# A change to a kernel

A Trainium2 kernel in Tile. Each change is traced through the code before it is run; then its result is given, and at the end why.

## The inputs

From the reference program:

~~~python
D_MODEL = 1024
BATCH = 1
SEQ = 1024
DEPTH = 2
N_MIXERS = 2
N_LRU_LAYERS = (DEPTH + N_MIXERS - 1) // N_MIXERS
N_RWKV_LAYERS = DEPTH // N_MIXERS
D_RNN = 1280
LRU_BLOCKS = 10
LRU_BLOCK = D_RNN // LRU_BLOCKS
CONV_WIDTH = 4
LRU_C = 8.0
LRU_MIN_RAD = 0.9
LRU_MAX_RAD = 0.999
RW_HEAD = 64
RW_HEADS = D_MODEL // RW_HEAD
LORA_DECAY = 64
LORA_AAA = 64
LORA_MV = 32
LORA_GATE = 160
N_SHIFT_MIX = 6
RW_GN_EPS = 64e-5
D_FF = ((8 * D_MODEL // 3 + 255) // 256) * 256
D_PLE = 256
RMS_EPS = 1e-6
kernel_name = "hawk_rwkv7_interleaved_trunk"
_first_inputs = setup_inputs
_narrow_inputs = setup_inputs
~~~

The reference program's inputs, by name, type and shape:

~~~text
x: float32 [1, 1024, 1024]
p: float32 [2, 1, 1024, 256]
norm_mix: float32 [2, 1024]
norm_ffn: float32 [2, 1024]
norm_ple: float32 [2, 1024]
norm_final: float32 [1024]
lru_w_in: float32 [1, 1024, 2560]
lru_b_in: float32 [1, 2560]
lru_conv_w: float32 [1, 4, 1280]
lru_conv_b: float32 [1, 1280]
lru_w_gate_a: float32 [1, 10, 128, 128]
lru_b_gate_a: float32 [1, 1280]
lru_w_gate_x: float32 [1, 10, 128, 128]
lru_b_gate_x: float32 [1, 1280]
lru_lambda: float32 [1, 1280]
lru_w_out: float32 [1, 1280, 1024]
lru_b_out: float32 [1, 1024]
rw_mu: float32 [1, 6, 1024]
rw_w_rkv: float32 [1, 3, 1024, 1024]
rw_w_o: float32 [1, 1024, 1024]
rw_w0: float32 [1, 1024]
rw_w1: float32 [1, 1024, 64]
rw_w2: float32 [1, 64, 1024]
rw_a0: float32 [1, 1024]
rw_a1: float32 [1, 1024, 64]
rw_a2: float32 [1, 64, 1024]
rw_v0: float32 [0, 1024]
rw_v1: float32 [0, 1024, 32]
rw_v2: float32 [0, 32, 1024]
rw_g1: float32 [1, 1024, 160]
rw_g2: float32 [1, 160, 1024]
rw_k_k: float32 [1, 1024]
rw_k_a: float32 [1, 1024]
rw_r_k: float32 [1, 16, 64]
rw_ln_w: float32 [1, 1024]
rw_ln_b: float32 [1, 1024]
ffn_w_in: float32 [2, 1024, 5632]
ffn_w_out: float32 [2, 2816, 1024]
ple_w_proj: float32 [2, 256, 1024]
ple_w_gate: float32 [2, 1024, 1024]
~~~

## The kernel

This version passes the check below. Parts that the changes do not touch are left out, as marked.

~~~python
import math
from contextlib import ExitStack, nullcontext
import concourse.bass as bass
import concourse.tile as tile
from concourse import mybir
from concourse._compat import with_exitstack
F32 = mybir.dt.float32
F32R = mybir.dt.float32r
AF = mybir.ActivationFunctionType
ALU = mybir.AluOpType
PSUM = bass.MemoryType.PSUM
T = 1024
TH = 512
D = 1024
KD = 8
NR = 10
NF = 22
EPS = 1e-6
GN_EPS = 64e-5
NC = TH // 64
# ... lines 21 to 47 left out
class Kern:
    def __init__(self, ctx, tc, A):
        self.tc, self.nc, self.A = tc, tc.nc, A
        nc = self.nc
        def pool(name, **kw):
            return ctx.enter_context(tc.tile_pool(name=name, bufs=1, **kw))
# ... lines 54 to 56 left out
        self.rp = pool("rp")
        self.xp = pool("xp")
        self.tp = pool("tp")
        self.hp = pool("hp")
        self.pp = pool("pp", space=PSUM)
        self.ep = self.pe = None
# ... lines 63 to 68 left out
        self.items = []
        self.rn = [None, None]
# ... lines 71 to 82 left out
        self.xn = [None, None]
# ... lines 84 to 93 left out
    def mm(self, out, lhsT, rhs, start=True, stop=True):
# ... lines 95 to 99 left out
    def ready(self, st):
        lat, bank, cond = st.need
        return (cond is None or cond()) and max(lat, self.bank_free[self.bank_n % BANKS] if bank else 0.0)
    def tick(self, wait=False):
        while self.streams and (wait or self.clock >= self.hold):
            ran = False
            for st in [*self.streams]:
                t = self.ready(st)
                if t is not False and t <= self.clock:
                    self.step(st)
# ... lines 110 to 112 left out
    def step(self, st):
        try:
            lat, bank, cond = next(st.gen)
            st.need = (self.clock + lat * self.slack, bank, cond)
            self.hold = self.clock + self.gap
        except StopIteration:
            self.streams.remove(st)
# ... lines 120 to 122 left out
    def until(self, cond):
        self.tick(True)
        while not cond():
            ts = [t for t in map(self.ready, self.streams) if t is not False]
            self.clock = max(self.clock, min(ts))
            self.tick(True)
    def pause(self, lat):
        if self.streams:
            end = self.clock + lat
            while self.clock < end and self.streams:
                self.tick(True)
                ts = [t for t in map(self.ready, self.streams) if t is not False]
                self.clock = min([end] + [t for t in ts if t > self.clock])
# ... lines 136 to 141 left out
    def sigmoid(self, out, x, bias=None, nbias=None):
        nc = self.nc
        if not self.region:
            nc.scalar.activation(out, x, AF.Sigmoid, **({} if bias is None else {"bias": bias}))
        else:
            nc.scalar.activation(out, x, AF.Exp, scale=-1.0, **({} if nbias is None else {"bias": nbias}))
            nc.scalar.activation(out, out, AF.Ln, bias=self.ones[: out.shape[0], 0:1])
            nc.scalar.activation(out, out, AF.Exp, scale=-1.0)
    def t2(self, nm, dt=F32):
        if nm in XN and self.region:
            return self.sp.tile([128, TH], dt, tag="x", name=nm, bufs=BX)
        return self.tp.tile([128, TH], dt, tag="t", name=nm, bufs=BT)
    def te(self, nm):
        return self.ep.tile([128, TH], F32, tag="t", name=nm, bufs=6)
    def ps(self, nm):
        if self.pe is not None:
            self.npe += 1
            if self.npe % 8 % 3:
                return self.pe.tile([128, TH], F32, tag="mm", name=nm, bufs=5)
        return self.pp.tile([128, TH], F32, tag="mm", name=nm, bufs=3)
# ... lines 162 to 168 stand in the diff
            if n >= bufs:
                return self.ep.tile(shape, dt, tag=tag, name=tag, bufs=more)
        return self.rp.tile(shape, dt, tag=tag, name=tag, bufs=bufs)
    def load_w(self, src, n, scale=None):
        nc = self.nc
        rows = src.shape[0]
# ... lines 175 to 181 stand in the diff
                    f, s = scale
                    i = f.shape[2]
                    rv = raw.rearrange("p (k i c) -> p k i c", i=i, c=s)
# ... lines 185 to 191 stand in the diff
                    nc.gpsimd.tensor_sub(hl[:rows, 1, :w], raw[:rows, :w], hl[:rows, 0, :w].bitcast(F32))
                else:
                    nc.gpsimd.tensor_scalar(hl[:rows, 0, :w], raw[:rows, :w], 1.0, 0.0, ALU.mult, ALU.add)
                    nc.vector.tensor_sub(hl[:rows, 1, :w], raw[:rows, :w], hl[:rows, 0, :w].bitcast(F32))
            hls.append(hl)
        return lambda i, a, b: hls[a // 512][:, i, a % 512 : a % 512 + b - a]
    def mm3(self, *products):
        n = max(len(p) for _, p in products)
        cut = (0, n) if len(products) == 1 else (0, 4, n) if n > 4 else (0, n - 1, n)
        for a, b in zip(cut, cut[1:]):
            for ps, pairs in products:
                for i in range(a, min(b, len(pairs))):
                    wh, wl, xh, xl = pairs[i] if not callable(pairs[i]) else pairs[i]()
                    self.mm(ps, wh, xh, i == 0, False)
                    self.tick()
                    self.mm(ps, wh, xl, False, False)
                    self.tick()
                    self.mm(ps, wl, xh, False, i == len(pairs) - 1)
                    self.tick()
                    if i % 4 == 3 and self.items:
                        self.items.pop(0)()
# ... lines 213 to 215 left out
    def halves(self, src, scale, xs, t, rows=128):
        w, m = {}, 512 // rows
        def pair(k):
            def f():
                c, a = k // m, k % m * rows
                if a == 0:
                    s = scale and (scale[0][:, c * m : c * m + m], scale[1])
                    w[c] = self.load_w(src[:, c * 512 : c * 512 + 512], 512, s)
                return (w[c](0, a, a + rows), w[c](1, a, a + rows), *xs(k, t))
            return f
        return [pair(k) for k in range(KD)]
    def wx(self, w, nk, xs, t):
        return [(w(0, k * 128, k * 128 + 128), w(1, k * 128, k * 128 + 128), *xs(k, t)) for k in range(nk)]
    def split(self, hi, lo, src, pool=False):
        nc = self.nc
        with self.aux():
            nc.scalar.copy(hi, src)
            (nc.gpsimd if pool else nc.vector).tensor_sub(lo, src, hi.bitcast(F32))
    def sq_add(self, k, t, first, pool=False):
        nc = self.nc
        if first:
            self.acc[t] = (self.ep if t and self.ep is not None else self.np).tile([128, TH], F32, tag="acc", name="acc", bufs=1)
            nc.scalar.activation(self.acc[t], self.h(k, t), AF.Square)
        else:
            sq = self.te("sq") if pool else self.t2("sq")
            nc.scalar.activation(sq, self.h(k, t), AF.Square)
            (nc.gpsimd if pool else nc.vector).tensor_add(self.acc[t], self.acc[t], sq)
    def rstd(self, t, r=None):
        nc = self.nc
        if not self.region:
            self.ln_exp()
        ps = self.ps("nps")
        if r is None:
            self.pause(PN)
        self.mm(ps, self.ones, self.acc[t])
        r = self.t2("rstd") if r is None else r
        nc.scalar.activation(r, ps, AF.Ln, bias=self.eps[:, 0:1], scale=1.0 / D)
        nc.scalar.activation(r, r, AF.Exp, scale=-0.5)
        return r
    def scaled(self, dst, k, t, gname, gi, r):
        self.nc.vector.scalar_tensor_tensor(dst, self.h(k, t), self.v(gname, gi + k), r, ALU.mult, ALU.mult)
    def norm_xn(self, t, gname, gi, keep=False, pool=()):
        r = self.rstd(t)
        self.rn[t] = None
        ext = "xb" if self.ep is not None and t == 1 else None
        self.xn[t] = [self.xq("xn", ext) for _ in range(4)]
        for k in range(KD):
            x = self.t2("xn")
            self.scaled(x, k, t, gname, gi, r)
            if keep:
# ... lines 266 to 271 stand in the diff
            self.raw = []
        if k % 2 == 0:
            self.raw.append(self.xq("raw"))
        hi, lo = self.raw[k // 2][:, 0, k % 2, :], self.raw[k // 2][:, 1, k % 2, :]
        with self.aux():
            nc.scalar.activation(hi, self.h(k, t), AF.Copy, scale=self.v(gname, gi + k))
            nc.vector.scalar_tensor_tensor(lo, self.h(k, t), self.v(gname, gi + k), hi.bitcast(F32), ALU.mult, ALU.subtract)
        if k == KD - 1:
            self.xn[t] = self.raw
    def raw_norm(self, t, keep=True):
        def norm():
            self.rn[t] = self.rstd(t, self.acc[t] if keep else self.t2("rstd"))
        self.items = [lambda: None, norm]
    def settle(self):
        while self.items:
            self.items.pop(0)()
    def xs(self, k, t):
        q = self.xn[t][k // 2]
        return q[:, 0, k % 2, :], q[:, 1, k % 2, :]
    def order(self, n, tail, ts):
        if len(ts) == 1:
            return [(i, ts[0]) for i in range(n)]
# ... lines 294 to 299 left out
    def out_proj(self, wload, nk, hid, ts, bias=None, last=False, nxt=None, raw=None):
        nc = self.nc
        ws = {}
        for nts in self.lead(self.order(KD, 4 if last else 0, ts), LEAD_O):
            qs = []
            for n, t in nts:
                if n not in ws:
                    ws[n] = wload(n)
                qs.append((self.ps("ops"), self.wx(ws[n], nk, hid, t)))
            self.mm3(*qs)
            self.flush()
            for (n, t), (ps, _) in zip(nts, qs):
                hs = self.h(n, t)
                with self.aux():
                    if bias is not None:
                        nc.vector.scalar_tensor_tensor(hs, ps, bias(n), hs, ALU.add, ALU.add)
                    else:
                        nc.vector.tensor_add(hs, hs, ps)
                if last:
                    self.sq_add(n, t, n == 0)
                    if raw is not None:
                        self.raw_x(n, t, *raw)
                    if n == KD - 1:
                        nxt(t)
    def hawk_consts(self):
        nc, cp = self.nc, self.cp
        lam = self.vec[:, _OFF["lam"] : _OFF["lam"] + NR]
        w = self.t2("lam")[:, 0 : 5 * NR].rearrange("p (i n) -> p i n", n=NR)
        ab, e, s, s2, acc = (w[:, i, :] for i in range(5))
        nc.vector.scalar_tensor_tensor(ab, lam, -1.0, lam, ALU.mult, ALU.max)
        nc.scalar.activation(e, ab, AF.Exp, scale=-1.0)
# ... lines 331 to 333 left out
        nc.vector.tensor_mul(s2, s, s)
        nc.vector.tensor_scalar(acc, s2, 1.0 / 19, 1.0 / 17, ALU.mult, ALU.add)
        for m in (15, 13, 11, 9, 7, 5, 3, 1):
            nc.gpsimd.tensor_mul(acc, acc, s2)
# ... lines 338 to 350 left out
    def hawk_w(self, c):
        A = self.A
        return [self.load_w(A["w_in"][NR + c], 1024), self.load_w(A["w_in"][c], 1024), self.load_w(A["w_gate"][c], 256)]
    def hawk_tile(self, c, ts=(0, 1)):
# ... lines 355 to 359 left out
        for t in ts:
# ... lines 361 to 377 left out
            pa = self.ps("pa")
# ... lines 379 to 408 left out
    def hawk(self, nxt):
        A = self.A
        c0 = 0
        for g in (3, 3, 4):
            if c0 == 0:
                gens = {}
                for c, t in HORD:
                    if t is None:
                        self.norm_xn(1, "norm_mix", 0, pool=(1, 3, 5, 7))
                    elif (c, t) in gens:
                        for _ in gens[c, t]:
                            pass
                    else:
                        gens[c, t] = self.hawk_tile(c, t)
                        next(gens[c, t])
            else:
                for c in range(c0, c0 + g):
                    for _ in self.hawk_tile(c):
                        pass
            ms = [self.hk[c][0] for c in range(c0, c0 + g)]
            self.out_proj(
                lambda n: self.load_w(A["w_out"][n, :, c0 * 128 : (c0 + g) * 128], g * 128),
                g, lambda k, t: (ms[k][:, 0, t, :], ms[k][:, 1, t, :]), (0, 1),
                bias=(lambda n: self.v("b_out", n)) if c0 == 0 else None, last=c0 + g == NR, nxt=nxt)
            c0 += g
    def ffn(self, l, ts, nxt, groups=(2, 4, 4, 4, 4, 4), f0=0, raw=None):
        nc, A = self.nc, self.A
        two = len(ts) == 2
        for g in groups:
            hd = {}
            for f in range(g):
                if two:
                    q = self.hid_tile(f, "hid")
                    for t in ts:
                        hd[f, t] = (q[:, 0, t, :], q[:, 1, t, :])
                else:
                    if f % 2 == 0:
                        q = self.xq("hid", "hid" if self.ep is not None and ts[0] == 1 else None)
                    hd[f, ts[0]] = (q[:, 0, f % 2, :], q[:, 1, f % 2, :])
                for t in ts:
                    pg, pu = self.ps("pg"), self.ps("pu")
                    if self.region and LEAD_F > 1 and f0 + f == 0:
                        self.mm3((pg, self.halves(A["ffn_in"][l, 0], None, self.xs, t)), (pu, self.halves(A["ffn_in"][l, NF], None, self.xs, t)))
                    else:
                        wg = self.load_w(A["ffn_in"][l, f0 + f], 1024)
                        wu = self.load_w(A["ffn_in"][l, NF + f0 + f], 1024)
                        self.mm3((pg, self.wx(wg, KD, self.xs, t)))
                        self.mm3((pu, self.wx(wu, KD, self.xs, t)))
                    sg = self.t2("sg")
                    if f0 + f == 0:
                        self.settle()
                    with self.aux():
                        rn = self.rn[t]
                        if rn is not None:
                            x = self.t2("pgr")
                            nc.vector.tensor_mul(x, pg, rn)
                            pg = x
                        if not self.region:
                            nc.scalar.activation(sg, pg, AF.Silu)
                        else:
                            self.sigmoid(sg, pg)
                            nc.vector.tensor_mul(sg, sg, pg)
                        nc.vector.tensor_mul(sg, sg, pu)
                        if rn is not None:
                            nc.vector.tensor_mul(sg, sg, rn)
                    self.split(*hd[f, t], sg)
            self.out_proj(
# ... lines 476 to 487 stand in the diff
                ph[k, t] = (q[:, 0, k, :], q[:, 1, k, :])
                self.split(*ph[k, t], raw)
        return ph
    def ple(self, l, ts, nxt, ph, n0=0, n1=KD, raw=None):
        nc, A = self.nc, self.A
        wg, wp = {}, {}
        for nts in self.lead(self.order(KD, 2, ts)[n0:n1], LEAD_E if n0 == 0 else 1):
            qs, pq = [], {}
            for n, t in nts:
                if len(nts) > 1:
                    qs.append((self.ps("pg"), self.halves(A["ple_gate"][l, n], None, self.xs, t)))
                else:
                    wg[n] = self.load_w(A["ple_gate"][l, n], 1024)
                    qs.append((self.ps("pg"), self.wx(wg[n], KD, self.xs, t)))
                    wp[n] = self.load_w(A["ple_proj"][l, n], 256)
            if len(nts) > 1:
                pq[n] = self.ps("pq")
                wp[n] = self.load_w(A["ple_proj"][l, n], 256)
                self.mm3((pq[n], self.wx(wp[n], 2, lambda k, t: ph[k, t], t)))
            self.mm3(*qs)
            self.settle()
            for (n, t), (pg, _) in reversed([*zip(nts, qs)]):
                if n not in pq:
                    if n not in wp:
                        wp[n] = self.load_w(A["ple_proj"][l, n], 256)
                    pq[n] = self.ps("pq")
                    self.mm3((pq[n], self.wx(wp[n], 2, lambda k, t: ph[k, t], t)))
                sg = self.t2("sg")
                with self.aux():
                    if self.rn[t] is not None:
                        nc.vector.tensor_mul(sg, pg, self.rn[t])
                        pg = sg
                    self.sigmoid(sg, pg)
                    nc.vector.tensor_mul(sg, sg, pq[n])
                    nc.vector.tensor_add(self.h(n, t), self.h(n, t), sg)
                self.sq_add(n, t, n == nts[-1][0] and nts[0][0] == 0)
                if raw is not None:
                    self.raw_x(n, t, *raw)
                if n == KD - 1:
                    nxt(t)
    def ple_last(self, l, t, ph, n=KD - 1):
        nc, A = self.nc, self.A
        self.ln_exp()
        wg, wp = self.load_w(A["ple_gate"][l, n], 1024), self.load_w(A["ple_proj"][l, n], 256)
        for k in (1, 3, 5):
            nc.gpsimd.tensor_scalar(self.h(k, t), self.h(k, t), self.v("norm_final", k), None, ALU.mult)
        r = self.te("r")
        for s in (slice(0, TH // 2), slice(TH // 2, TH)):
            def part(pairs):
                return [(wh, wl, xh[:, s], xl[:, s]) for wh, wl, xh, xl in pairs]
            pg, pq = self.ps("pg")[:, s], self.ps("pq")[:, s]
# ... lines 539 to 545 stand in the diff
            nc.vector.tensor_add(h, h, sg)
            nc.scalar.activation(sq, h, AF.Square)
            ps = self.ps("nps")[:, s]
            self.mm(ps, self.ones, self.acc[t][:, s], True, False)
            self.mm(ps, self.ones, sq, False, True)
            nc.scalar.activation(r[:, s], ps, AF.Ln, bias=self.eps[:, 0:1], scale=1.0 / D)
            nc.scalar.activation(r[:, s], r[:, s], AF.Exp, scale=-0.5)
            for k in range(0, KD, 2):
                x = self.t2("fin").rearrange("p (k c) -> p k c", k=2)
                for i in range(2):
                    if k + i in (1, 3, 5):
                        nc.gpsimd.tensor_mul(x[:, i], self.h(k + i, t)[:, s], r[:, s])
# ... lines 558 to 560 left out
                nc.sync.dma_start(A["out"][:, k : k + 2, t * TH + s.start : t * TH + s.stop], x)
    def final(self, t):
        nc = self.nc
        r = self.rstd(t)
        for k in range(KD):
            x = self.t2("fin")
            self.scaled(x, k, t, "norm_final", 0, r)
            nc.sync.dma_start(self.A["out"][:, k, t * TH : (t + 1) * TH], x)
    def rwkv_consts(self):
# ... lines 570 to 577 left out
        for k, x in self.nb.items():
            nc.vector.tensor_scalar(x, self.vec[:, _OFF[k] : _OFF[k] + 8], -1.0, None, ALU.mult)
        self.xlast = cp.tile([128, KD], F32, name="xlast")
        self.last = cp.tile([128, 4], F32, name="last")
        self.m12 = cp.tile([128, 3, KD, 2], F32, name="m12")
        for i, j in enumerate((1, 4, 5)):
# ... lines 584 to 590 left out
        self.h_d = {(k, t): self.dr.tile([128, TH], F32, name=f"h{k}{t}") for k in range(KD) for t in range(2)}
        self.hb_d = [self.dr.tile([128, TH], F32, name=f"hb{k}") for k in range(KD)]
        self.xn_d = [self.dr.tile([128, TH], F32, name=f"xn{k}") for k in range(KD)]
        self.vt_d = [[self.dr.tile([64, 2, NC, 64], F32, name=f"vt{j}{t}") for t in range(2)] for j in range(KD)]
        self.act_d = {(nm, j, t): self.dr.tile([128, TH], F32, name=f"{nm}{j}{t}")
                      for nm in "rkvwagobq" for j in range(KD) for t in range(2)}
    def pre_rwkv(self, t):
        nc = self.nc
        def norm():
            self.rn[t] = r = self.rstd(t, self.acc[t])
            for k in range(KD):
                nc.sync.dma_start(self.h_d[k, t], self.h(k, t))
                (nc.gpsimd if k % 2 and self.region else nc.vector).tensor_mul(self.h(k, t), self.h(k, t), r)
                if t == 0:
                    nc.vector.tensor_copy(self.xlast[:, k : k + 1], self.H[0][:, k, TH : TH + 1])
        if self.region:
            self.items = [lambda: None] * IN + [norm]
        else:
            norm()
    def xn_b(self, k0, k1):
        if k0 == 0:
            self.xn[1] = [self.xq("xn") for _ in range(4)]
# ... lines 613 to 621 left out
    def rwkv_mix(self, xn, j, ext=None):
        nc = self.nc
        m = [self.xq("mix", ext) for _ in range(4)]
        def xs(k, t):
            return m[k // 2][:, 0, k % 2, :], m[k // 2][:, 1, k % 2, :]
# ... lines 627 to 634 left out
    def rwkv_proj(self, t):
        nc, A = self.nc, self.A
        xn = self.H[0]
# ... lines 638 to 641 left out
        def first(ws, rows=128):
            xs = self.xs
# ... lines 644 to 646 left out
        def shifted(cur, prev, p0, n, i):
            z, y = self.t2("z"), self.t2("y")
            last = self.last[0:n, i : i + 1]
# ... lines 650 to 735 left out
        def proj(i, j, nm, ext=None, xs=None, mid=None, n0=4):
            if xs is None:
                xs = self.rwkv_mix(xn, j, ext)
# ... lines 739 to 777 left out
        def loras():
            q = self.xq("lora")
            ws = [(A["lora_" + nm], (self.m12[:, i], 64)) for i, nm in enumerate("wa")]
            pw, pa = first(ws) if self.region else (*first(ws[:1]), *first(ws[1:]))
# ... lines 782 to 794 left out
        nc, A = self.nc, self.A
# ... lines 796 to 804 left out
    def scan(self):
        nc, sp, pp = self.nc, self.sp, self.spp
# ... lines 807 to 809 left out
        q0, q1, q2, q3, ev, od, lo, hi = (cst[:, i : i + 1] for i in range(448, 456))
        NG = 8
        S = [[None, None] for _ in range(NG)]
        V_ = [None] * NG
        ys_ = [None] * NG
        s1 = [0] * NG
        inv = [0] * NG
        s2 = [0] * NG
# ... lines 818 to 825 left out
        def ld(nm, j, t, tt=tt):
# ... lines 827 to 834 left out
        held = []
# ... lines 836 to 845 left out
        def stage1():
# ... lines 847 to 858 left out
            nxt = None
            for P, (t, g, jj) in enumerate(order):
                G, j = 4 * t + g, 2 * g + jj
                if nxt is None:
                    yield 0, False, have("awkr", j, t)
                    nxt = prep(t, j)
# ... lines 865 to 876 left out
                PC = sp.tile([128, NC], F32, tag="PC", name="PC", bufs=4)
# ... lines 878 to 882 left out
                for c4 in range(0, NC, 4):
# ... lines 884 to 893 left out
                    if c4 + 4 == NC:
                        nc.vector.scalar_tensor_tensor(rt, rt, self.v("r_k", j), kt, ALU.mult, ALU.mult)
                        nc.sync.dma_start(self.act_d["b", j, t], rt)
                        nxt = None
                        if P + 1 < len(order):
                            t_, g_, jj_ = order[P + 1]
                            if have("awkr", 2 * g_ + jj_, t_)():
                                nxt = prep(t_, 2 * g_ + jj_)
# ... lines 902 to 926 left out
                SV = sp.tile([128, NC, 2, 64], F32, tag="SV", name="SV", bufs=3)
# ... lines 928 to 949 left out
        def inverse():
# ... lines 951 to 962 left out
            for G in range(NG):
                yield 0, False, (lambda: s1[G] % 10 == 2)
                with ahead():
                    X = sp.tile([128, 16, 2, 16], F32, tag="inv", name="X", bufs=3)
# ... lines 967 to 1022 left out
        def stage2():
            ahead = lambda: self.ahead(AHEAD_S2)
            for G in range(NG):
# ... lines 1026 to 1029 left out
                for c in range(NC):
# ... lines 1031 to 1035 left out
                    for jj in range(2):
                        PC, ZLs, BKt, _, RBs, SV = S[G][jj]
# ... lines 1038 to 1059 left out
                    if upd:
                        for ps, ZL, RB, z, ss, PC, BKt, SV, V, yp in T:
                            for hh, me, ot in HV:
                                self.mm(ps[me, 2, :], BKt[:, c, hh, :], SV[:, c, hh, :])
                            with ahead():
                                for hh, me, ot in HV:
                                    dst = SV[me, c + 1, hh, :] if c < NC - 1 else ss[me]
                                    nc.vector.scalar_tensor_tensor(
                                        dst, ps[me, 2, :], PC[me, c : c + 1], ss[me], ALU.mult, ALU.add)
# ... lines 1069 to 1071 left out
                    if upd and c == NC - 1:
                        for j, x in zip(pairs, T):
                            nc.sync.dma_start(self.st_d[j], x[4])
                    if cc == 3:
                        with ahead():
                            for jj in range(2):
                                y = ys[jj][:, (c - 3) * 64 : (c + 1) * 64].rearrange("p (c s) -> p c s", s=64)
                                nc.scalar.copy(y, yps[:, jj])
                                nc.vector.tensor_add(y, y, self.zu[jj][:, 3:7])
                    s2[G] = c + 1
# ... lines 1082 to 1084 left out
        def norm2():
            for G in range(NG):
                t, g = G // 4, G % 4
                for jj, j in enumerate((2 * g, 2 * g + 1)):
                    yield 0, False, (lambda: s2[G] == NC and have("g", j, t)())
# ... lines 1090 to 1104 left out
                    nc.scalar.activation(sq, sq, AF.Exp, scale=-0.5)
# ... lines 1106 to 1115 left out
        self.clock = self.hold = 0.0
# ... lines 1117 to 1122 left out
    def rwkv_o(self, t, k0, k1):
        if k0 == 0:
            ext = "xb" if self.ep is not None and t == 1 else None
            self.xn[t] = [self.xq("on", ext) for _ in range(4)]
        for k in range(k0, k1):
            o = self.t2("on")
            self.nc.sync.dma_start(o, self.act_d["o", k, t])
            self.split(*self.xs(k, t), o)
    def rwkv_out(self, t, k0, k1, last=False, nxt=None, raw=None):
        self.out_proj(lambda n: self.load_w(self.A["w_o"][n, :, k0 * 128 : k1 * 128], (k1 - k0) * 128),
                      k1 - k0, lambda k, t: self.xs(k0 + k, t), (t,), last=last, nxt=nxt, raw=raw)
@with_exitstack
# ... lines 1135 to 1141 stand in the diff
    with ExitStack() as c:
        extra(c)
        K.hawk_consts()
        for t in range(2):
            for k in range(KD):
                nc.sync.dma_start(K.h(k, t), A["x"][:, k, t * TH : (t + 1) * TH])
                K.sq_add(k, t, k == 0, t == 1)
            if t == 0:
# ... lines 1150 to 1162 stand in the diff
        for k in range(KD):
            nc.sync.dma_start(K.hb_d[k], K.h(k, 1))
        loras, proj = K.rwkv_proj(0)
        loras()
        K.ln_exp()
        proj(1, 2, "k", "xb")
        proj(0, 0, "r")
    K.ep = K.pe = None
    c = ExitStack()
    K.scan_begin(c.enter_context(tc.tile_pool(name="sp", bufs=1)),
                 c.enter_context(tc.tile_pool(name="spp", bufs=1, space=PSUM)))
    K.scan()
    proj(2, 3, "v", mid=lambda: K.xn_b(0, 4), n0=N0)
# ... lines 1176 to 1178 left out
    def raw_ple(t):
        K.raw_norm(t, False)
        ph.update(K.ple_in(0, (t,)))
    K.ffn(0, (1,), raw_ple, (2, 4, 4, 4, 4), 4, ("norm_ple", 0))
    K.ple(0, (1,), K.pre_rwkv, ph, raw=("norm_mix", 8))
# ... lines 1184 to 1188 left out
    proj(2, 3, "v", mid=lambda: K.rwkv_o(0, 0, 4), n0=NV)
    assert not K.items
    K.flush()
    K.until(lambda: K.n2[2])
    K.rwkv_o(0, 4, 6)
    K.rwkv_in(0)
    K.rwkv_out(0, 0, 6)
    K.until(lambda: K.n2[3])
    K.slack, K.gap = PACE[1]
    K.rwkv_o(0, 6, KD)
    K.rwkv_out(0, 6, KD, True, K.raw_norm, ("norm_ffn", 8))
    ph = {}
# ... lines 1201 to 1213 stand in the diff
    k, n = w.shape
    return w.reshape(k // 128, 128, n // 128, 128).transpose(2, 1, 0, 3).reshape(n // 128, 128, k)
def _cols(a):
    return a.reshape(-1, 128).T
def layout(i):
    import numpy as np
    f = np.ascontiguousarray
    vec = {
        "norm_mix": i["norm_mix"], "norm_ffn": i["norm_ffn"], "norm_ple": i["norm_ple"], "norm_final": i["norm_final"],
        "b_in": i["lru_b_in"], "conv_w": i["lru_conv_w"], "conv_b": i["lru_conv_b"], "b_a": i["lru_b_gate_a"],
        "b_x": i["lru_b_gate_x"], "lam": i["lru_lambda"], "b_out": i["lru_b_out"], "mu": i["rw_mu"], "w0": i["rw_w0"],
        "a0": i["rw_a0"], "k_k": i["rw_k_k"], "k_a": i["rw_k_a"], "r_k": i["rw_r_k"], "ln_w": i["rw_ln_w"],
        "ln_b": i["rw_ln_b"],
    }
    w1, w2, a1, a2, g1, g2 = (i["rw_" + k][0] for k in ("w1", "w2", "a1", "a2", "g1", "g2"))
# ... lines 1229 to 1237 left out
    return {
        "x": f(i["x"][0].T.reshape(8, 128, 1024).transpose(1, 0, 2)),
        "p": f(i["p"][:, 0].transpose(0, 2, 1).reshape(2, 2, 128, 1024).transpose(0, 2, 1, 3)),
        "vec": f(np.concatenate([_cols(vec[k]) for k, _ in _VECS], axis=1)),
# ... lines 1242 to 1244 left out
        "ffn_in": f(np.stack([_tiles(w) for w in i["ffn_w_in"]])),
        "ffn_out": f(np.stack([_tiles(w) for w in i["ffn_w_out"]])),
# ... lines 1247 to 1250 left out
        "lora_g": f(_tiles(g1[:, :128])[0]),
        "lora_gb": f(np.concatenate([g1[:, 128:]] * 2, axis=1).reshape(8, 128, 64).transpose(1, 0, 2).reshape(128, 512)),
        "lora2_w": f(np.concatenate([w2, w2])),
        "lora2_a": f(np.concatenate([a2, a2])),
        "lora2_g": f(g2[:128]),
        "lora2_gb": f(np.concatenate([g2[128:]] * 3)),
        "cst": cst,
        "ple_proj": f(np.stack([_tiles(w) for w in i["ple_w_proj"]])),
        "ple_gate": f(np.stack([_tiles(w) for w in i["ple_w_gate"]])),
    }
def kernel(**inputs):
    import numpy as np
# ... lines 1263 to 1269 stand in the diff
    with tile.TileContext(nc) as tc:
        tile_trunk(tc, A)
    r = run_bass_kernel_spmd(nc, [{"in_" + n: a for n, a in arrays.items()}], core_ids=[0])
    out = r.results[0]["out"]
    return np.ascontiguousarray(out.transpose(1, 0, 2).reshape(1024, 1024).T).reshape(1, 1024, 1024)
~~~

## The check

Each version is built for the chip and then run in the instruction-level simulator with its race detector on. The run must end, and the outputs must be finite and agree with the reference within bounds. A version can fail by a data race, a semaphore race, a deadlock, NaN or inf, wrong values, a read of memory that it has not written, or a refusal by the build. The simulator fills memory that was never written with NaN and refuses most reads of bytes that still belong to an earlier tile. Tile gives a tile its slot at its first write; tiles of one tag take their slots in the order in which the code first writes them, while other ready work may be reordered; a deadlock over slots is found when the kernel is built.

## Change 1, to the kernel above

~~~diff
--- before.py
+++ after.py
@@ -162,7 +162,7 @@
     def xq(self, nm, ext=None):
         if ext is None:
             return self.xp.tile([128, 2, 2, TH], F32R, tag="xq", name=nm, bufs=6)
-        return self.ep.tile([128, 2, 2, TH], F32R, tag=ext, name=nm, bufs={"xb": 4, "hid": 2}[ext])
+        return self.ep.tile([128, 2, 2, TH], F32R, tag=ext, name=nm, bufs={"xb": self.nxb, "hid": 2}[ext])
     def ring(self, tag, shape, dt, bufs, more):
         if self.ep is not None:
             self.nring[tag] = n = (self.nring.get(tag, 0) + 1) % (bufs + more)
@@ -175,7 +175,7 @@
         hls = []
         for c in range(0, n, 512):
             w = min(512, n - c)
-            raw = self.ring("raw", [128, 512], F32, 2, 2)
+            raw = self.ring("raw", [128, 512], F32, 2, 4)
             with self.aux():
                 nc.sync.dma_start(raw[:rows, :w], src[:, c : c + w])
                 if scale is not None:
@@ -185,7 +185,7 @@
                     q = 512 // (i * s)
                     f = f[:, c // (i * s) : c // (i * s) + q].unsqueeze(3)
                     nc.vector.tensor_mul(rv, rv, f.to_broadcast([128, q, i, s]))
-            hl = self.ring("whl", [128, 2, 512], F32R, 4, 4)
+            hl = self.ring("whl", [128, 2, 512], F32R, 4, 7)
             with self.aux():
                 if self.half:
                     nc.scalar.copy(hl[:rows, 0, :w], raw[:rows, :w])
@@ -266,6 +266,19 @@
                 self.nc.sync.dma_start(self.xn_d[k], x)
             self.split(*self.xs(k, t), x, k in pool)
         self.pause(4500)
+    def norm_later(self, t, gname, gi, keep=False):
+        r = self.rstd(t)
+        self.rn[t] = None
+        xn = [self.xq("xn", "xb") for _ in range(4)]
+        self.xn[t] = xn
+        def some(k0):
+            for k in (k0, k0 + 1):
+                x = self.t2("xn")
+                self.scaled(x, k, t, gname, gi, r)
+                if keep:
+                    self.nc.sync.dma_start(self.xn_d[k], x)
+                self.split(*self.xs(k, t), x)
+        self.items = [lambda k0=k0: some(k0) for k0 in range(0, KD, 2)]
     def raw_x(self, k, t, gname, gi):
         nc = self.nc
         if k == 0:
@@ -476,12 +489,132 @@
                 lambda n: self.load_w(A["ffn_out"][l, n, :, f0 * 128 : (f0 + g) * 128], g * 128),
                 g, lambda k, t: hd[k, t], ts, last=f0 + g == NF, nxt=nxt, raw=raw)
             f0 += g
+    def norm_s(self, t, gname, gi):
+        nc = self.nc
+        r = self.rstd(t)
+        self.rn[t] = None
+        b11 = self.xq("xs", "xb")
+        t12 = [self.xq("xs", "xb") for _ in range(2)]
+        b2 = [self.xq("xs", "xb"), self.xq("xs")]
+        t34 = [self.xq("xs", "xb"), self.xq("xs", "hid")] if self.nxb > 4 else [self.xq("xs") for _ in range(2)]
+        def two(x):
+            return x.rearrange("p (b s) -> p b s", s=TH // 2)
+        def put(dst, src, lo):
+            nc.scalar.copy(dst[0], src)
+            lo.tensor_sub(dst[1], src, dst[0].bitcast(F32))
+        a, b = slice(0, TH // 2), slice(TH // 2, TH)
+        for k in range(4):
+            x, y, u, v = (self.t2("xn") for _ in range(4))
+            self.scaled(x, k, t, gname, gi, r)
+            self.scaled(y, k + 4, t, gname, gi, r)
+            q = b11.rearrange("p i a (b s) -> p i (a b) s", s=TH // 2)
+            put([q[:, i, k, :] for i in range(2)], x[:, a], nc.vector)
+            nc.vector.tensor_sub(u[:, a], x[:, b], x[:, a])
+            nc.vector.tensor_sub(u[:, b], y[:, b], u[:, a])
+            nc.gpsimd.tensor_sub(v[:, a], y[:, b], x[:, b])
+            nc.vector.tensor_sub(v[:, b], y[:, a], u[:, b])
+            for q, src, lo in ((t12, u, nc.vector), (b2, y, nc.vector), (t34, v, nc.gpsimd)):
+                q = q[k // 2].rearrange("p i a (b s) -> p i a b s", s=TH // 2)
+                put([q[:, i, :, k % 2, :] for i in range(2)], two(src), lo)
+        def pair(q, j):
+            return lambda k, i: q[k // 2].rearrange("p i a (b s) -> p i a b s", s=TH // 2)[:, i, j, k % 2, :]
+        self.xsb = {
+            "B11": lambda k, i: b11.rearrange("p i a (b s) -> p i (a b) s", s=TH // 2)[:, i, k, :],
+            "T1": pair(t12, 0), "T2": pair(t12, 1), "B21": pair(b2, 0), "B22": pair(b2, 1),
+            "T3": pair(t34, 0), "T4": pair(t34, 1),
+        }
+    def strassen_w(self, g, u):
+        nc = self.nc
+        g0, u0, u1, g1 = raw = [self.ring("raw", [128, 512], F32, 2, 4) for _ in range(4)]
+        for x, src in zip(raw, (g[:, 0:512], u[:, 0:512], u[:, 512:1024], g[:, 512:1024])):
+            nc.sync.dma_start(x, src)
+        s1, s2, s3, s4 = (self.te("ws") for _ in range(4))
+        def split(x, lo):
+            hl = self.ring("whl", [128, 2, 512], F32R, 4, 7)
+            nc.scalar.copy(hl[:, 0, :], x)
+            lo.tensor_sub(hl[:, 1, :], x, hl[:, 0, :].bitcast(F32))
+            return lambda k, i: hl[:, i, k * 128 : k * 128 + 128]
+        w = {"A11": split(g0, nc.gpsimd)}
+        nc.vector.tensor_add(s1, u0, u1)
+        w["S1"] = split(s1, nc.gpsimd)
+        nc.vector.tensor_sub(s2, s1, g0)
+        w["S2"] = split(s2, nc.vector)
+        nc.vector.tensor_sub(s4, g1, s2)
+        w["A12"] = split(g1, nc.gpsimd)
+        w["S4"] = split(s4, nc.vector)
+        nc.vector.tensor_sub(s3, g0, u0)
+        w["S3"] = split(s3, nc.gpsimd)
+        w["A22"] = split(u1, nc.gpsimd)
+        return w
+    def ffn_s(self, l, t, nxt, groups, mid=None, raw=None):
+        nc, A = self.nc, self.A
+        a, b = slice(0, TH // 2), slice(TH // 2, TH)
+        def prod(ps, w, x, start, stop):
+            for k in range(4):
+                wh, wl, xh, xl = w(k, 0), w(k, 1), x(k, 0), x(k, 1)
+                for i, (p, q) in enumerate(((wh, xh), (wh, xl), (wl, xh))):
+                    nc.tensor.matmul(ps[:, a], lhsT=p, rhs=q, start=start and k + i == 0, stop=stop and k == 3 and i == 2,
+                                     skip_group_check=True)
+        X = self.xsb
+        f, hd, hold, todo = 0, {}, None, None
+        def finish(last):
+            w, pa, s4, sg, fq, fj = last
+            def seven():
+                prod(pa, w["S3"], X["T3"], False, False)
+                nc.vector.tensor_add(s4[:, a], pa[:, a], s4[:, a])
+            def four():
+                prod(pa, w["A22"], X["T4"], False, True)
+                nc.vector.tensor_mul(sg[:, b], sg[:, b], s4[:, a])
+                nc.vector.tensor_mul(sg[:, a], sg[:, a], pa[:, a])
+                self.split(fq[:, 0, fj, :], fq[:, 1, fj, :], sg)
+            return seven, four
+        def out(f0, g, last):
+            self.out_proj(
+                lambda n: self.load_w(A["ffn_out"][l, n, :, f0 * 128 : (f0 + g) * 128], g * 128),
+                g, lambda k, t: (hd[f0 + k][0][:, 0, hd[f0 + k][1], :], hd[f0 + k][0][:, 1, hd[f0 + k][1], :]),
+                (t,), last=last, nxt=nxt, raw=raw if last else None)
+        nq = 0
+        for g in groups:
+            for i in range(g):
+                if i % 2 == 0:
+                    q = self.xq("hid", "hid" if nq % 2 and self.nxb == 4 else None)
+                    nq += 1
+                hd[f + i] = q, i % 2
+                w = self.strassen_w(A["ffn_in"][l, f + i], A["ffn_in"][l, NF + f + i])
+                pa, pb, pc = self.ps("sA"), self.ps("sB"), self.ps("sC")
+                st, s4, sg = (self.t2(x) for x in ("st", "s4", "sg"))
+                seven, four = finish(hold) if hold else (lambda: None,) * 2
+                prod(pa, w["A11"], X["B11"], True, False)
+                nc.scalar.copy(st[:, a], pa[:, a])
+                seven()
+                prod(pb, w["S1"], X["T1"], True, False)
+                nc.scalar.copy(s4[:, a], pb[:, a])
+                prod(pa, w["S2"], X["T2"], False, False)
+                nc.scalar.copy(st[:, b], pa[:, a])
+                four()
+                prod(pc, w["A12"], X["B21"], True, True)
+                nc.vector.tensor_add(sg[:, a], pc[:, a], st[:, a])
+                prod(pb, w["S4"], X["B22"], False, True)
+                nc.vector.tensor_add(sg[:, b], pb[:, a], st[:, b])
+                nc.scalar.activation(sg, sg, AF.Silu)
+                hold = w, pa, s4, sg, q, i % 2
+                if todo is not None:
+                    out(*todo)
+                    todo = None
+            todo = f, g, f + g == NF
+            f += g
+        seven, four = finish(hold)
+        seven()
+        four()
+        if mid is not None:
+            mid()
+        out(*todo)
     def ple_in(self, l, ts):
         nc, A = self.nc, self.A
         ph = {}
         for t in ts:
             s = slice(t * TH, (t + 1) * TH)
-            q = self.xq("ph", "hid" if len(ts) == 2 and t == 1 else None)
+            q = self.xq("ph", "hid" if self.ep is not None and t == 1 else None)
             for k in range(2):
                 raw = self.t2("praw")
                 nc.sync.dma_start(raw, A["p"][l, :, k, s])
@@ -539,7 +672,8 @@
             self.mm3((pg, part(self.wx(wg, KD, self.xs, t))))
             self.mm3((pq, part(self.wx(wp, 2, lambda k, t: ph[k, t], t))))
             sg, sq, h = self.te("sg")[:, s], self.te("sq")[:, s], self.h(n, t)[:, s]
-            nc.scalar.activation(sg, pg, AF.Exp, scale=-1.0)
+            nc.vector.tensor_mul(sg, pg, self.rn[t][:, s])
+            nc.scalar.activation(sg, sg, AF.Exp, scale=-1.0)
             nc.scalar.activation(sg, sg, AF.Ln, bias=self.ones[:, 0:1])
             nc.scalar.activation(sg, sg, AF.Exp, scale=-1.0)
             nc.vector.tensor_mul(sg, sg, pq)
@@ -1135,7 +1269,8 @@
 def tile_trunk(ctx, tc, A, stop=None):
     K = Kern(ctx, tc, A)
     nc = tc.nc
-    def extra(c):
+    def extra(c, nxb=4):
+        K.nxb = nxb
         K.ep = c.enter_context(tc.tile_pool(name="ep", bufs=1))
         K.pe = c.enter_context(tc.tile_pool(name="pe", bufs=1, space=PSUM))
         K.H[1] = K.ep.tile([128, KD, TH + 1], F32, name="h1")
@@ -1150,13 +1285,13 @@
                 K.w0 = K.hawk_w(0)
                 K.norm_xn(0, "norm_mix", 0)
                 K.rwkv_consts()
-        K.hawk(lambda t: K.norm_xn(t, "norm_ffn", 0, t == 1))
+        K.hawk(lambda t: K.norm_s(t, "norm_ffn", 0) if t == 0 else None)
         ph = {}
         def norm_ple(t):
             ph.update(K.ple_in(0, (t,)))
             K.norm_xn(t, "norm_ple", 0)
         K.half = True
-        K.ffn(0, (0,), norm_ple)
+        K.ffn_s(0, 0, norm_ple, (2, 4, 4, 4, 4, 4), lambda: K.norm_later(1, "norm_ffn", 0, True))
         K.ffn(0, (1,), None, (2,), 0)
         K.ple(0, (0,), K.pre_rwkv, ph, raw=("norm_mix", 8))
         K.ffn(0, (1,), None, (2,), 2)
@@ -1201,13 +1336,12 @@
     K.ffn(1, (0,), None, FA)
     K.until(lambda: not K.streams)
     c.close()
-    extra(ctx)
+    extra(ctx, 5)
     K.items = [lambda: None] * 2 + [lambda: K.rwkv_o(1, 0, 4)] + [lambda: None] * 1 + [lambda: K.rwkv_o(1, 4, KD), lambda: (K.rwkv_in(1), [ph.update(K.ple_in(1, (t,))) for t in range(2)])]
     K.ffn(1, (0,), lambda t: K.norm_xn(0, "norm_ple", 8), FB, NF - sum(FB))
-    K.rwkv_out(1, 0, KD, True, lambda t: K.norm_xn(t, "norm_ffn", 8))
-    K.ple(1, (0,), K.final, ph, 0, 4)
-    K.ffn(1, (1,), lambda t: K.norm_xn(t, "norm_ple", 8))
-    K.ple(1, (0,), K.final, ph, 4, KD)
+    K.rwkv_out(1, 0, KD, True, lambda t: K.norm_s(t, "norm_ffn", 8))
+    K.ple(1, (0,), K.final, ph)
+    K.ffn_s(1, 1, lambda t: K.raw_norm(t, False), (2, 4, 4, 4, 4, 4), raw=("norm_ple", 8))
     K.ple(1, (1,), None, ph, 0, KD - 1)
     K.ple_last(1, 1, ph)
 def _tiles(w):
@@ -1263,7 +1397,7 @@
     import concourse.bacc as bacc
     from concourse.bass_utils import run_bass_kernel_spmd
     arrays = layout({k: np.asarray(v) for k, v in inputs.items()})
-    nc = bacc.Bacc("TRN2", target_bir_lowering=False, num_devices=1)
+    nc = bacc.Bacc("TRN2", target_bir_lowering=False, num_devices=1, dynamic_dma_scratch_size=1024)
     A = {n: nc.dram_tensor("in_" + n, a.shape, mybir.dt.from_np(a.dtype), kind="ExternalInput").ap()
          for n, a in arrays.items()}
     A["out"] = nc.dram_tensor("out", (128, 8, 1024), F32, kind="ExternalOutput").ap()
~~~

### Trace

1. The hunks, in order.
 - `xq`: tag "xb" takes `self.nxb` slots (8 KiB each).
 - `load_w`: ring "raw" 2+2 becomes 2+4; ring "whl" 4+4 becomes 4+7.
 - `norm_later`: norm of t=1 into four "xb" tiles, as four entries of `self.items`.
 - `norm_s`, `strassen_w`, `ffn_s`: seven half-size products in place of eight; tags xb, xq, hid, t, ep "t", raw, whl, mm.
 - `ple_in`: t=1 goes to "hid" whenever `ep` exists.
 - `ple_last`: `pg` times `self.rn[t][:, s]` before Exp.
 - `extra(c, nxb=4)`: the last call passes 5.
 - Trunk: `norm_s` for t=0 after hawk, `ffn_s`, reordered last phase.
 - `Bacc(... dynamic_dma_scratch_size=1024)`.

2. Is the algebra right? A11=g0, A12=g1, A21=u0, A22=u1; B11, B12 are the two column halves of x, B21, B22 of y. The code has s1=u0+u1, s2=s1-g0, s4=g1-s2, s3=g0-u0; T1=B12-B11, T2=B22-T1, T3=B22-B12. `v[:, b] = y[:, a] - u[:, b]` is B21-T2, the negative of Winograd's T4, so its product must be added.
 - `pa` holds A11·B11, copied to st[a]; then +S2·T2, copied to st[b]; then +S3·T3; then +A22·T4, which is C21, up of columns a.
 - `pb` holds S1·T1, copied to s4; then +S4·B22. sg[b] = pb+st[b] is C12. sg[a] = pc+st[a] is C11.
 - `seven` gives s4 = P5+U3 = C22.
 `four` multiplies sg[b] by C22 and sg[a] by C21. Gate and up match in both halves.

3. Do indices agree between writer and reader? For k=2, `u` viewed as [128, 2, 256] goes to `q[:, i, :, 0, :]` of tile 1; the reader `pair(t12, 1)(2, i)` takes `[:, i, 1, 0, :]` of tile 1, which is u[b]=T2. B11 merges strides 512 and 256 into index k. `whl` holds four k-chunks of 128, hence `hl[:, i, k*128 : k*128+128]`. All bytes read are written; `s4` and each PSUM tile are read only in `[:, a]`.

4. PSUM flags: `pa` is read while its group is open. The Trainium skill's PSUM page allows a synchronised mid-group read, and for the matmuls here only a `first_mm` in the same bank clears bits. `pa`, `pb`, `pc` are separate 2 KiB tiles, so another group's start cannot hit them. Only the first of 12 matmuls of P1, P5 and P2 has start. VectorE takes one PSUM input in each new op, writes land in SBUF, and the GpSimd subs read SBUF only. These close, with `skip_group_check=True` on every matmul of `prod`.

5. Can the delayed tail deadlock on slots? Across one iteration the held items are pa, S3 and A22 weights, s4, sg.
 - mm: 3+5 slots, at most the held pa plus three new or the out tiles.
 - whl: 2 held, 8 loads of `out`, then 7 new. Worst alignment puts the held two in the rp four, with the next S1, S2, A12, S4 there too. A11 lies in ep, so P1 runs, then `seven` frees S3's slot for A12; S1·T1 then frees one for S4. Neither needs a later weight.
 - raw: 4 live of 6. ws: 4 of 6, first written s1, s2, s4, s3.
 - tag "t": `norm_s` has r, x, y, u, v live, five; `ffn_s` has s4, sg held plus st, s4, sg, five. `BT` is left out, so whether it is at least five is not shown.

6. xq slots, first phase, nxb=4. `norm_s` takes xb ×4 (b11, two t12, b2[0]) and xq ×3 (b2[1], t34). Of 6 xq, 3 remain; `ffn_s` hid tiles alternate xq and hid, 11 in all, with at most three live: two of one group, one of the next. At the end `mid` runs after `four`, so all xb are free for the four of `norm_later`. Then `ple_in` takes 1 xq and `norm_xn` takes 4. Closes.

7. Do `norm_later`'s items all run? The last group has g=4, so each of its eight products reaches i=3 and pops one item: four pops at most needed, eight offered. They read acc[1] in `ep`; `out`'s `sq_add` writes acc[0], from another pool. The later `ffn(0, (1,), ...)` reads xn[1], with rn[1]=None, and xn_d is still stored (`keep`=True).

8. Last phase, nxb=5. `rwkv_o` holds 4 xb until `rwkv_out` ends; `norm_s(1)` needs xb ×5, b2[1] in xq and t34[1] in hid. xq: xn[0] 4 + ph[·,0] 1 + b2[1] = 6. hid: ph[·,1] + t34[1] = 2. Exactly full, no more. `ple(1, (0,))` needs no new xq and frees five. `ffn_s` then has hid in xq (at most three) beside b2[1]. In the last out, `raw_x` needs 4 beside the group's 2 hid tiles: 6, with b2[1] released after the last product using it. Closes.

9. Who writes `rn[1]` for `ple` and `ple_last`? `raw_norm(1, False)` sets two items. The first gate product of `ple` has eight k, popping at i=3 and i=7, and `settle` follows; rn[1] exists before its first use. raw_x leaves h·gamma without rstd, so `tensor_mul(sg, pg, rn)` in both places restores it. acc[1] is that of `ffn_s`'s last out. For t=0 `norm_xn` sets rn[0] to None. Closes.

10. Space, last phase, in bytes per partition. ep: t 12288, xb 40960, hid 16384, raw 8192, whl 28672, h1 16416, acc 2048 = 124960. rp 4096+16384 = 20480. xp 49152. H[0], if it is the size of h1, 16416. np acc 2048. Sum 213056. With 229376 active and scratch at 1024, if that counts bytes per partition, 15296 remain for tag "t" (2048 each) and constants. BT of five leaves 5056, six leaves 3008; the `vec` columns are about 1.1 KB. BT and the constant tiles are left out, so the total cannot be formed. The growth of 16 KiB (24 in the last phase) is mostly met by 15 KiB of freed scratch. The scratch serves SWDGE rings by the Trainium skill's SBUF page; every printed DMA is on `nc.sync`, which uses none.

11. Weighing. No printed line gives a cycle, a wrong operand or an unwritten read. The riskiest new access is the accumulation into `pa` after its mid-group copy and across the next iteration; it closes by its own bank and a start flag only on its first matmul. Residual risks, in order of being met: SBUF space (H), then slots of tag "t" (D), both resting on constants not printed. The forecast is that the version passes.

Verdict before the run: it passes the check (chance of passing: 75 in 100).

### Result

The version passed the check. It also gave the right result on a Trainium2 chip.

## Why change 1 passed

A near version deadlocked:

~~~text
DeadlockException: Deadlock detected!
Tile xs_24286 (needed by I-24304, InstTensorCopy from kernel.py::503) is waiting for a slot of tag 'xq' of pool 'xp' (bufs=6); all of that tag's slots are held by ph_23745, ph_23754, xn_23928, xn_23929, xn_23930, xn_23931.
Tile xn_24309 (needed by I-24316, InstTensorTensor from kernel.py::514) is waiting for a slot of tag 't' of pool 'tp' (bufs=5); all of that tag's slots are held by rstd_24278, xn_24291, xn_24306, xn_24307, xn_24308.
Tile pg_24585 (needed by I-24591, InstMatmult from kernel.py::95) is waiting for a slot of tag 'mm' of pool 'pe' (bufs=5); all of that tag's slots are held by pg_24370, pg_24531, pq_24400, pq_24453, pq_24507.
[cut]
~~~

From that version to this one (the hunks that bear on the fault; one other is left out):

~~~diff
--- before.py
+++ after.py
@@ -163,5 +163,5 @@
         if ext is None:
             return self.xp.tile([128, 2, 2, TH], F32R, tag="xq", name=nm, bufs=6)
-        return self.ep.tile([128, 2, 2, TH], F32R, tag=ext, name=nm, bufs={"xb": 4, "hid": 2}[ext])
+        return self.ep.tile([128, 2, 2, TH], F32R, tag=ext, name=nm, bufs={"xb": self.nxb, "hid": 2}[ext])
     def ring(self, tag, shape, dt, bufs, more):
         if self.ep is not None:
@@ -497,5 +497,5 @@
         t12 = [self.xq("xs", "xb") for _ in range(2)]
         b2 = [self.xq("xs", "xb"), self.xq("xs")]
-        t34 = [self.xq("xs") for _ in range(2)]
+        t34 = [self.xq("xs", "xb"), self.xq("xs", "hid")] if self.nxb > 4 else [self.xq("xs") for _ in range(2)]
         def two(x):
             return x.rearrange("p (b s) -> p b s", s=TH // 2)
@@ -578,5 +578,5 @@
             for i in range(g):
                 if i % 2 == 0:
-                    q = self.xq("hid", "hid" if nq % 2 else None)
+                    q = self.xq("hid", "hid" if nq % 2 and self.nxb == 4 else None)
                     nq += 1
                 hd[f + i] = q, i % 2
@@ -615,5 +615,5 @@
         for t in ts:
             s = slice(t * TH, (t + 1) * TH)
-            q = self.xq("ph", "hid" if len(ts) == 2 and t == 1 else None)
+            q = self.xq("ph", "hid" if self.ep is not None and t == 1 else None)
             for k in range(2):
                 raw = self.t2("praw")
@@ -1270,5 +1270,6 @@
     K = Kern(ctx, tc, A)
     nc = tc.nc
-    def extra(c):
+    def extra(c, nxb=4):
+        K.nxb = nxb
         K.ep = c.enter_context(tc.tile_pool(name="ep", bufs=1))
         K.pe = c.enter_context(tc.tile_pool(name="pe", bufs=1, space=PSUM))
@@ -1336,10 +1337,10 @@
     K.until(lambda: not K.streams)
     c.close()
-    extra(ctx)
+    extra(ctx, 5)
     K.items = [lambda: None] * 2 + [lambda: K.rwkv_o(1, 0, 4)] + [lambda: None] * 1 + [lambda: K.rwkv_o(1, 4, KD), lambda: (K.rwkv_in(1), [ph.update(K.ple_in(1, (t,))) for t in range(2)])]
     K.ffn(1, (0,), lambda t: K.norm_xn(0, "norm_ple", 8), FB, NF - sum(FB))
     K.rwkv_out(1, 0, KD, True, lambda t: K.norm_s(t, "norm_ffn", 8))
     K.ple(1, (0,), K.final, ph)
-    K.ffn_s(1, 1, K.raw_norm, (4, 4, 4, 4, 4, 2), raw=("norm_ple", 8))
+    K.ffn_s(1, 1, lambda t: K.raw_norm(t, False), (2, 4, 4, 4, 4, 4), raw=("norm_ple", 8))
     K.ple(1, (1,), None, ph, 0, KD - 1)
     K.ple_last(1, 1, ph)
~~~

It holds because, in the last phase, the tiles live together fit their tags exactly. While `norm_s(1)` runs, the pending `K.ple(1, (0,), K.final, ph)` still needs xn[0] (four xq) and ph[0].

In the near version ph[1] also sat in xq, because `len(ts) == 2` is false for the call `K.ple_in(1, (t,))`. The message shows the result: all six xq are held by two `ph` and four `xn`, and `xs_24286` waits. That version's `norm_s` wanted three xq: `b2[1]` and both `t34`. The `xn` wait on tag 't' and the `pg` wait on 'mm' likely follow from it.

Here `self.ep is not None and t == 1` sends ph[1] to "hid", and `extra(ctx, 5)` with the `self.nxb > 4` branch sends `t34` to a fifth xb and to hid. So xq holds 4 + 1 + 1 = 6, hid holds 1 + 1 = 2, and xb holds 5. `nq % 2 and self.nxb == 4` then keeps the later hid tiles out of the full hid tag.

The deciding rule, that a tile waits until a slot of its tag is free, comes from the message. Which tiles are live comes from the code.

The trace in hindsight. Step 8 decided it: it counts xq, hid and xb in the last phase, and xq is the tag that the near version overfilled.

Step 7 is false in one clause, that the items read acc[1]: `norm_later` runs `r = self.rstd(t)` at once, and the items read `r`, so its conclusion stands. Its eight pops are right: the last group's out_proj has g=4, and LEAD_O may pair products, but each product still passes i=3 once. 

Steps 5 and 10 left doubts on `BT` and the SBUF sum. The message prints bufs=5 for tag 't', matching the five live tiles of step 5; the pass settles that the build found space.

To carry over. When a change makes a norm write extra operand tiles while another half's normed tiles still await use, count every live tile of each tag at that point, including those whose tag an `ext` condition chooses.
